# A change to a kernel

A Trainium2 kernel in Tile. Each change is traced through the code before it is run; then its result is given, and at the end why.

## The inputs

From the reference program:

~~~python
D_MODEL = 1024
BATCH = 1
SEQ = 256
DEPTH = 2
GRID_W = 64
CTX_LEN = 256
CHUNK = 64
N_MIXERS = 2
RET_HEADS = 4
RET_QK = D_MODEL
RET_V = 2 * D_MODEL
RET_DK = RET_QK // RET_HEADS
RET_DV = RET_V // RET_HEADS
RET_IN = 2 * RET_QK + 2 * RET_V
GLA_HEADS = 4
GLA_K = D_MODEL // 2
GLA_V = D_MODEL
GLA_DK = GLA_K // GLA_HEADS
GLA_DV = GLA_V // GLA_HEADS
GLA_GATE_RANK = 16
GLA_TAU = 16.0
GLA_IN = 2 * GLA_K + 2 * GLA_V + 2 * GLA_GATE_RANK
D_FF = ((8 * D_MODEL // 3 + 255) // 256) * 256
N_EXPERTS = 8
TOP_K = 2
D_FF_EXPERT = 7 * D_MODEL // 2
ROPE_BASE = 10000.0
EPS = 1e-6
N_RET = (DEPTH + 1) // 2
N_GLA = DEPTH // 2
kernel_name = 'hybrid_retention_gla_moe_prefix_dit'
_drawn_inputs = setup_inputs
def setup_inputs(seed: int = 0) -> dict:
    key = jax.random.key(seed)
    keys = iter(jax.random.split(key, 32))
    f32 = jnp.float32
    d = D_MODEL
    def nrm(shape, scale):
        return jax.random.normal(next(keys), shape, f32) * scale
    base_decay = jnp.log(-jnp.log1p(-(2.0 ** (-5.0 - jnp.arange(RET_HEADS, dtype=f32)))))
    return {
        'x': nrm((BATCH, SEQ, d), 1.0),
        'c': nrm((BATCH, d), 1.0),
        'ctx': nrm((BATCH, CTX_LEN, d), 1.0),
        'c_ctx': nrm((d,), 1.0),
        'ada_w': nrm((DEPTH, d, 6 * d), 0.5 * d ** -0.5),
        'ada_b': nrm((DEPTH, 6 * d), 0.02),
        'norm_mix_g': 1.0 + nrm((DEPTH, d), 0.02),
        'norm_ffn_g': 1.0 + nrm((DEPTH, d), 0.02),
        'final_g': 1.0 + nrm((d,), 0.02),
        'ret_w_in': nrm((N_RET, d, RET_IN), d ** -0.5),
        'ret_log_decay': base_decay[None, None, :] + nrm((N_RET, 2, RET_HEADS), 0.1),
        'ret_gn_w': 1.0 + nrm((N_RET, RET_V), 0.02),
        'ret_gn_b': nrm((N_RET, RET_V), 0.02),
        'ret_w_out': nrm((N_RET, RET_V, d), RET_V ** -0.5),
        'gla_w_in': nrm((N_GLA, d, GLA_IN), d ** -0.5),
        'gla_w_gate_up': nrm((N_GLA, 2, GLA_GATE_RANK, GLA_K), GLA_GATE_RANK ** -0.5),
        'gla_b_gate': nrm((N_GLA, 2, GLA_K), 0.1),
        'gla_norm_g': 1.0 + nrm((N_GLA, GLA_V), 0.02),
        'gla_w_out': nrm((N_GLA, GLA_V, d), GLA_V ** -0.5),
        'ffn_w_gate': nrm((N_RET, d, D_FF), d ** -0.5),
        'ffn_w_up': nrm((N_RET, d, D_FF), d ** -0.5),
        'ffn_w_down': nrm((N_RET, D_FF, d), D_FF ** -0.5),
        'moe_w_router': nrm((N_GLA, d, N_EXPERTS), d ** -0.5),
        'moe_w_gate': nrm((N_GLA, N_EXPERTS, d, D_FF_EXPERT), d ** -0.5),
        'moe_w_up': nrm((N_GLA, N_EXPERTS, d, D_FF_EXPERT), d ** -0.5),
        'moe_w_down': nrm((N_GLA, N_EXPERTS, D_FF_EXPERT, d), D_FF_EXPERT ** -0.5),
    }
def setup_inputs(seed=0):
    import zlib
    import numpy as np
    out = dict(_drawn_inputs(seed))
    spreads = {}
    factors = {'norm_mix_g': 3.826,
     'norm_ffn_g': 4.301,
     'final_g': 3.003,
     'ret_gn_w': 8.0,
     'ret_gn_b': 8.0,
     'gla_b_gate': 5.438,
     'gla_norm_g': 8.0}
    for name, (base, spread) in spreads.items():
        noise = np.random.default_rng([zlib.crc32(name.encode()), seed]).standard_normal(out[name].shape)
        drawn = base * np.exp(spread * noise) if base else spread * noise
        out[name] = jnp.asarray(drawn.astype(out[name].dtype))
    for name, factor in factors.items():
        out[name] = (out[name] * factor).astype(out[name].dtype)
    return out
~~~

## The kernel

This version passes the check below. Parts that the changes do not touch are left out, as marked.

~~~python
from contextlib import ExitStack
import concourse.bass as bass
import concourse.tile as tile
from concourse import mybir
from concourse._compat import with_exitstack
F32 = mybir.dt.float32
F32R = mybir.dt.float32r
AF = mybir.ActivationFunctionType
OP = mybir.AluOpType
P = 128
D = 1024
KT = D // P
NTOK = 512
DFF = 2816
EPS = 1e-6
STREAMS = ((0, slice(256, 512)), (1, slice(0, 256)))
@with_exitstack
def tile_hybrid(ctx: ExitStack, tc: tile.TileContext, a, out, stages=("ret", "ffn", "gla", "moe"), dbg=None):
    nc = tc.nc
    dbg = dbg or {}
    cp = ctx.enter_context(tc.tile_pool(name="cp", bufs=1))
    wp = ctx.enter_context(tc.tile_pool(name="wp", bufs=3))
    def wraw(src):
        raw = wp.tile([P, 2048], F32, tag="raw", name="raw", bufs=4)
        k = src.shape[1]
        v = raw[:, :k * src.shape[2]].rearrange("p (k n) -> p k n", k=k)
        nc.sync.dma_start(v, src)
        return v
    def wsplit(src):
        raw = wraw(src)
        k = src.shape[1]
        hi = wp.tile([P, 2048], F32R, tag="whi", name="whi")[:, :k * src.shape[2]].rearrange("p (k n) -> p k n", k=k)
        lo = wp.tile([P, 2048], F32R, tag="wlo", name="wlo")[:, :k * src.shape[2]].rearrange("p (k n) -> p k n", k=k)
        nc.scalar.copy(hi, raw)
        nc.vector.tensor_sub(lo, raw, hi.bitcast(F32))
        return hi, lo
    def rows(w, r0, nr, c0, ncol):
        return w[r0:r0 + nr, c0:c0 + ncol].rearrange("(k p) n -> p k n", p=P)
    def mm3(ps, lh, ll, rh, rl, first, last):
        nc.tensor.matmul(ps, lh, rh, start=first, stop=False)
        nc.tensor.matmul(ps, lh, rl, start=False, stop=False)
        nc.tensor.matmul(ps, ll, rh, start=False, stop=last)
    base = cp.tile([P, 258], F32, name="base")
    vec = cp.tile([P, 128], F32, name="vec")
# ... lines 45 to 53 left out
    adab = cp.tile([96, 128], F32, name="adab")
    nc.scalar.dma_start(adab, a["ada_b"].rearrange("l (r p) -> (l r) p", p=P))
    ident = base[:, 0:128]
    selb = base[:, 128:256]
    sel2 = base[:, 256:258]
    ones = cp.tile([P, P], F32, name="ones")
    nc.vector.memset(ones, 1.0 / D)
    epsc = cp.tile([P, 1], F32, name="epsc")
    nc.vector.memset(epsc, EPS)
    act = ExitStack()
    ap = act.enter_context(tc.tile_pool(name="ap", bufs=1, side="right", reuse_waits="tile"))
    xT = ap.tile([P, KT, NTOK], F32, name="xT")
    hh = ap.tile([P, KT, NTOK], F32R, name="hh")
    hl = ap.tile([P, KT, NTOK], F32R, name="hl")
    vecT = cp.tile([P, 128], F32, name="vecT")
    adabT = cp.tile([P, 96], F32, name="adabT")
    cT = cp.tile([P, KT, 32], F32, name="cT")
    nc.vector.memset(cT, 0.0)
    mods = [cp.tile([P, 48, 2], F32, name=f"mod{i}") for i in range(2)]
    tp = ctx.enter_context(tc.tile_pool(name="tp", bufs=3))
    one1 = cp.tile([1, P], F32, name="one1")
    nc.vector.memset(one1, 1.0)
    state = {}
    def new_ps(name="ps", bufs=6, tag="ps"):
        return state["pp"].tile([P, 512], F32, tag=tag, name=name, bufs=bufs)
    def gain(layer, which, base_col):
        A = cp.tile([P, KT, 2], F32, name=f"A{layer}{which}")
        g = vecT[:, base_col:base_col + 8].unsqueeze(2).to_broadcast([P, KT, 2])
        sc = mods[layer][:, which * 24 + 8:which * 24 + 16, :]
        nc.vector.scalar_tensor_tensor(A, sc, 1.0, g, OP.add, OP.mult)
        return A
    def ada_chunk(layer, c, row=None):
        ps = new_ps("psada")
        for hf in range(2):
# ... lines 88 to 91 left out
        part = tp.tile([P, 512], F32, tag="sq", name="part")
# ... lines 93 to 101 left out
    def gate_row(c):
        def row(part):
            cs = slice((c - 10) * 512, (c - 9) * 512)
            ps = new_ps("psrow")
            abrow = tp.tile([P, 512], F32, tag="sq", name="abrow")[0:1, :]
            nc.scalar.dma_start(abrow, a["ada_b"][1:2, c * 512:c * 512 + 512])
            nc.tensor.matmul(ps, selb, part, start=True, stop=False)
            nc.tensor.matmul(ps, one1, abrow, start=False, stop=True)
            nc.scalar.copy(state["g2b"][:, cs], ps)
        return row
    def rstd_from(ps, n):
        w = wp.tile([P, 2048], F32, tag="raw", name="nrm", bufs=4)
        t, r, u = (w[:, i * NTOK:i * NTOK + n] for i in range(3))
        nc.scalar.activation(t, ps, AF.Sqrt, bias=epsc)
        nc.vector.reciprocal(r, t)
        nc.vector.scalar_tensor_tensor(u, ps, EPS, r, OP.add, OP.mult)
        nc.vector.tensor_tensor(u, u, r, OP.mult)
        nc.vector.tensor_scalar(u, u, -0.5, 1.5, OP.mult, OP.add)
        nc.vector.tensor_tensor(r, r, u, OP.mult)
        return r
    def norm(layer, which, A, streams):
# ... lines 123 to 125 left out
        ps = new_ps("psms")
        for kt in range(KT):
            sq = tp.tile([P, NTOK], F32, tag="sq", name="sq")
# ... lines 129 to 131 left out
        for kt in range(KT):
            tmp = tp.tile([P, NTOK], F32, tag="sq", name="tmp")
            for s, sl in streams:
                B = mods[layer][:, which * 24 + kt, s:s + 1]
# ... lines 136 to 140 left out
    def add_gated(mt, ps, layer, which, streams, off=0):
        for s, sl in streams:
            g = mods[layer][:, which * 24 + 16 + mt, s:s + 1]
            nc.vector.scalar_tensor_tensor(xT[:, mt, sl], ps[:, sl.start - off:sl.stop - off], g, xT[:, mt, sl],
                                           OP.mult, OP.add)
    with ExitStack() as ph:
        state["pp"] = ph.enter_context(tc.tile_pool(name="pp", bufs=8, space=bass.MemoryType.PSUM))
        ctxt = wraw(a["ctx"][0].rearrange("(t p) n -> p t n", p=P))
        latt = wraw(a["x"][0].rearrange("(t p) n -> p t n", p=P))
        ps = new_ps("psv")
# ... lines 151 to 153 left out
        for kt in range(KT):
# ... lines 155 to 159 left out
        ps = new_ps("psv2")
# ... lines 161 to 166 left out
        A = gain(0, 0, 16)
        if "ret" in stages:
# ... lines 169 to 172 left out
            A = gain(0, 1, 32)
            norm(0, 1, A, STREAMS)
            ffn(tc, nc, a, locals(), new_ps, wsplit, rows, mm3, add_gated)
        if "gla" in stages:
# ... lines 177 to 181 left out
            A = gain(1, 0, 24)
# ... lines 183 to 189 left out
        if "moe" in stages:
            if "xT_in2" in dbg:
                nc.sync.dma_start(xT, dbg["xT_in2"])
            gp = ctx.enter_context(tc.tile_pool(name="g2p", bufs=1, reuse_waits="tile"))
            g2b = state["g2b"] = gp.tile([P, D], F32, name="g2b")
            for c in (10, 11):
                ada_chunk(1, c, gate_row(c))
            A = gain(1, 1, 40)
# ... lines 198 to 201 left out
def retention(tc, nc, a, env, new_ps, wsplit, wraw, rows, mm3, add_gated, ada_chunk):
    hh, hl, vecT, ident, cp, tp, epsc = (env[k] for k in ("hh", "hl", "vecT", "ident", "cp", "tp", "epsc"))
    w_in = a["ret_w_in"][0]
    w_out = a["ret_w_out"][0]
    with ExitStack() as ph:
        rp = ph.enter_context(tc.tile_pool(name="rp", bufs=1, reuse_waits="tile"))
        rope = rp.tile([P, 2, 2, 256], F32, name="rope")
        nc.scalar.dma_start(rope, a["k_rope"])
        ld = rp.tile([P, 2, 4], F32, name="ld")
        nc.scalar.dma_start(ld, a["ret_log_decay"][0].unsqueeze(0).to_broadcast([P, 2, 4]))
        lg = rp.tile([P, 2, 4], F32, name="lg")
        nc.scalar.activation(lg, ld, AF.Exp)
        nc.vector.tensor_scalar(lg, lg, -1.0, None, OP.mult)
        lg256 = rp.tile([P, 2, 4], F32, name="lg256")
        nc.vector.tensor_scalar(lg256, lg, 256.0, None, OP.mult)
        def mask(h):
            tab = wraw(a["k_ret"])
            dm = rp.tile([P, 384], F32, tag="dm", name="dm")
            cm = rp.tile([P, 384], F32, tag="cm", name="cm")
            e = [tp.tile([P, NTOK], F32, tag="sq", name=f"e{i}")[:, :384] for i in range(2)]
# ... lines 222 to 227 left out
            e = [tp.tile([P, NTOK], F32, tag="sq", name=f"x{i}")[:, :384] for i in range(2)]
            nc.scalar.activation(e[0], tab[:, 0, :], AF.Exp, scale=f, bias=lg256[:, 0, h:h + 1])
            nb = rp.tile([P, 1], F32, tag="nb", name="nb")
# ... lines 231 to 236 left out
        def qk_proj(h):
            res = []
            for which, c0 in (("q", h * 256), ("k", 3072 + h * 256)):
                wh, wl = wsplit(rows(w_in, 0, D, c0, 256))
                t = rp.tile([P, 2, NTOK], F32, tag="t" + which, name="t" + which)
                for dt in range(2):
# ... lines 243 to 247 left out
                    sw = rp.tile([P, 256], F32, tag="sw", name="sw")
# ... lines 249 to 255 left out
        def scores(qT, kT, dm, cm):
            pc = rp.tile([P, 2, NTOK], F32, tag="pc", name="pc")
            pl = rp.tile([P, 2, 256], F32, tag="pl", name="pl")
# ... lines 259 to 272 left out
        def v_proj(h):
            v = rp.tile([P, 4, 512], F32, tag="v", name="v")
# ... lines 275 to 285 left out
        def pv(pc, pl, v):
            o = rp.tile([P, 4, 512], F32, tag="o", name="o")
            for tt in range(4):
# ... lines 289 to 294 left out
                st = rp.tile([P, 6], F32, tag="st", name="st", bufs=2)
                mv = rp.tile([P, 2], F32, tag="mv", name="mv", bufs=2)
# ... lines 297 to 299 left out
                w = rp.tile([P, 4], F32, tag="w4", name="w4", bufs=2)
# ... lines 301 to 309 left out
        def g_proj(h):
            g = rp.tile([P, 4, NTOK], F32, tag="g", name="g")
            for hf in range(2):
                wh, wl = wsplit(rows(w_in, 0, D, 1024 + h * 512 + hf * 256, 256))
                for m in range(2):
                    ps = new_ps()
                    ms = slice(m * 128, m * 128 + 128)
                    for kt in range(KT):
                        mm3(ps, wh[:, kt, ms], wl[:, kt, ms], hh[:, kt, :], hl[:, kt, :], kt == 0, kt == KT - 1)
                    nc.scalar.activation(g[:, hf * 2 + m, :], ps, AF.Silu)
            return g
        def gated(h, o, g):
            oh = rp.tile([P, 4, NTOK], F32R, tag="oh", name="oh")
            ol = rp.tile([P, 4, NTOK], F32R, tag="ol", name="ol")
            for ft in range(4):
# ... lines 325 to 327 left out
                u = tp.tile([P, NTOK], F32, tag="sq", name="u")
# ... lines 329 to 334 left out
        def out_proj(h, oh, ol):
            ws = [wsplit(rows(w_out, h * 512 + hf * 256, 256, 0, D)) for hf in range(2)]
            for mt in range(KT):
                ps = new_ps()
                ms = slice(mt * 128, mt * 128 + 128)
                for ft in range(4):
                    wh, wl = ws[ft // 2]
                    mm3(ps, wh[:, ft % 2, ms], wl[:, ft % 2, ms], oh[:, ft, :], ol[:, ft, :], ft == 0, ft == 3)
                add_gated(mt, ps, 0, 0, STREAMS)
# ... lines 344 to 360 left out
def ffn(tc, nc, a, env, new_ps, wsplit, rows, mm3, add_gated):
    ada_chunk = env["ada_chunk"]
    hh, hl, tp = (env[k] for k in ("hh", "hl", "tp"))
    wg, wu, wd = (a["ffn_w_" + n][0] for n in ("gate", "up", "down"))
    with ExitStack() as ph:
        fp = ph.enter_context(tc.tile_pool(name="fp", bufs=2, reuse_waits="tile"))
        def up(c):
            gh, gl = wsplit(rows(wg, 0, D, c * 256, 256))
            uh, ul = wsplit(rows(wu, 0, D, c * 256, 256))
            ah = fp.tile([P, 2, NTOK], F32R, tag="ah", name="ah")
            al = fp.tile([P, 2, NTOK], F32R, tag="al", name="al")
            for m in range(2):
                ms = slice(m * 128, m * 128 + 128)
                pg, pu = new_ps(), new_ps()
                for ps, wh, wl in ((pg, gh, gl), (pu, uh, ul)):
                    for kt in range(KT):
                        mm3(ps, wh[:, kt, ms], wl[:, kt, ms], hh[:, kt, :], hl[:, kt, :], kt == 0, kt == KT - 1)
                t = tp.tile([P, NTOK], F32, tag="sq", name="t")
                nc.scalar.activation(t, pg, AF.Silu)
                nc.vector.tensor_tensor(t, t, pu, OP.mult)
                nc.scalar.copy(ah[:, m, :], t)
                nc.vector.tensor_sub(al[:, m, :], t, ah[:, m, :].bitcast(F32))
            return ah, al
        def down(c, ah, al):
            wh, wl = wsplit(rows(wd, c * 256, 256, 0, D))
            for mt in range(KT):
                ps = new_ps()
                ms = slice(mt * 128, mt * 128 + 128)
                for ft in range(2):
                    mm3(ps, wh[:, ft, ms], wl[:, ft, ms], ah[:, ft, :], al[:, ft, :], ft == 0, ft == 1)
                add_gated(mt, ps, 0, 1, STREAMS)
        prev = None
# ... lines 393 to 400 left out
def gla(tc, nc, a, env, new_ps, wsplit, rows, mm3, add_gated):
    hh, hl, tp, vecT, ident, epsc = (env[k] for k in ("hh", "hl", "tp", "vecT", "ident", "epsc"))
    wp = env["wp"]
    w_in, w_out = a["gla_w_in"][0], a["gla_w_out"][0]
    lat = slice(256, 512)
    H = 4
    with ExitStack() as ph:
        gp = ph.enter_context(tc.tile_pool(name="gp", bufs=1, reuse_waits="tile"))
        masks = gp.tile([P, 7, 128], mybir.dt.uint8, name="masks")
        q, kl, b, c, sf, pb = (gp.tile([P, H, 256], F32, name=n) for n in ("q", "kl", "b", "c", "sf", "pb"))
        v_tiles, r_tiles = (gp.tile([P, 4, 512], F32, name="v"), gp.tile([P, 4, 256], F32, name="r"))
        gb_stack = ExitStack()
        gb = gb_stack.enter_context(tc.tile_pool(name="gb", bufs=1, reuse_waits="tile"))
        lvl = wp.tile([P, 2048], F32, tag="raw", name="lvl", bufs=4)[:, :896]
        nc.gpsimd.dma_start(lvl, a["k_lvl"])
        nc.gpsimd.tensor_copy(masks.rearrange("p l t -> p (l t)"), lvl)
        kc = gb.tile([P, H, 256], F32, name="kc")
        L = gb.tile([P, 2, H, NTOK], F32, name="L")
        wup = gb.tile([33, 2, 512], F32, name="wup")
# ... lines 420 to 423 left out
        one = gb.tile([P, 256], F32, name="one")
        nc.gpsimd.memset(one, 1.0)
        aT = gb.tile([33, NTOK], F32, name="aT")
        nc.gpsimd.memset(aT[32:33, :], 1.0)
        wh, wl = wsplit(rows(w_in, 0, D, 3072, 32))
        ps = new_ps()
        for kt in range(KT):
            mm3(ps[0:32, :], wh[:, kt, :], wl[:, kt, :], hh[:, kt, :], hl[:, kt, :], kt == 0, kt == KT - 1)
        nc.vector.tensor_copy(aT[0:32, :], ps[0:32, :])
        def gate_z(d):
            for h in range(H):
                ps = new_ps()
                nc.tensor.matmul(ps, wup[:, d, h * 128:(h + 1) * 128], aT, start=True, stop=True)
                e = tp.tile([P, NTOK], F32, tag="sq", name="e")
                nc.scalar.activation(e, ps, AF.Abs)
                nc.scalar.activation(e, e, AF.Exp, scale=-1.0)
                nc.scalar.activation(e, e, AF.Ln, bias=1.0)
                nc.vector.scalar_tensor_tensor(L[:, d, h, :], ps, 0.0, e, OP.min, OP.subtract)
        def k_proj(p):
            wh, wl = wsplit(rows(w_in, 0, D, 1536 + p * 256, 256))
            for m in range(2):
                ps = new_ps()
                ms = slice(m * 128, m * 128 + 128)
                for kt in range(KT):
                    mm3(ps, wh[:, kt, ms], wl[:, kt, ms], hh[:, kt, :], hl[:, kt, :], kt == 0, kt == KT - 1)
                nc.scalar.copy(kc[:, 2 * p + m, :], ps[:, 0:256])
                nc.scalar.copy(kl[:, 2 * p + m, :], ps[:, lat])
        def q_proj(p):
            wh, wl = wsplit(rows(w_in, 0, D, p * 256, 256))
            ps = new_ps()
            for m in range(2):
                ms = slice(m * 128, m * 128 + 128)
                for kt in range(KT):
                    mm3(ps[:, m * 256:m * 256 + 256], wh[:, kt, ms], wl[:, kt, ms], hh[:, kt, lat], hl[:, kt, lat],
                        kt == 0, kt == KT - 1)
            nc.scalar.activation(q[:, 2 * p:2 * p + 2, :].rearrange("p h t -> p (h t)"), ps, AF.Copy, scale=128 ** -0.5)
        def expmul(x, e, m):
            nc.scalar.activation(x, e, AF.Exp, scale=1.0 / 16.0)
            nc.vector.tensor_tensor(x, x, m, OP.mult)
        def cumulate():
# ... lines 464 to 466 left out
            for h in range(H):
                f, r = L[:, 0, h, :], L[:, 1, h, :]
                scan(b[:, h, :], one, f[:, lat], 0.0, OP.mult, OP.add)
                scan(c[:, h, :][:, ::-1], one, r[:, lat][:, ::-1], 0.0, OP.mult, OP.add)
            for h in range(H):
                f, r = L[:, 0, h, :], L[:, 1, h, :]
                scan(sf[:, h, 0:255][:, ::-1], one[:, 0:255], f[:, 1:256][:, ::-1], 0.0, OP.mult, OP.add)
                scan(pb[:, h, 1:256], one[:, 0:255], r[:, 0:255], 0.0, OP.mult, OP.add)
            for t in (sf, pb):
                expmul(t, t, kc)
        def scores(p):
            hs = slice(2 * p, 2 * p + 2)
            qp, kp, bp, cp_ = q[:, hs, :], kl[:, hs, :], b[:, hs, :], c[:, hs, :]
            pd = gc.tile([P, 2, 2, 128], F32, tag="pd", name="pd")
            po = gc.tile([P, 2, 2, 128], F32, tag="po", name="po")
            pc = gc.tile([P, 2, 2, 256], F32, tag="pc", name="pc")
            ps = new_ps()
            psv = ps.rearrange("p (h j t) -> p h j t", h=2, j=2)
            for h in range(2):
                for jt in range(2):
                    js = slice(jt * 128, jt * 128 + 128)
                    nc.tensor.matmul(psv[:, h, jt, :], kp[:, h, js], qp[:, h, js], start=True, stop=True)
            nc.scalar.activation(pd.rearrange("p h j t -> p (h j t)"), ps, AF.Copy, scale=2.0)
            for lv, s in enumerate((128, 64, 32, 16, 8, 4, 2, 1)):
                dq = gc.tile([P, 2, 256], F32, tag="dq", name="dq", bufs=2)
                dk = gc.tile([P, 2, 256], F32, tag="dk", name="dk", bufs=2)
                def blk(t):
                    return t.rearrange("p h (n u s) -> p (h n) u s", u=2, s=s)
                B, C, Q, K = blk(bp), blk(cp_), blk(dq), blk(dk)
                n = 256 // s
# ... lines 497 to 506 left out
                for h in range(2):
                    for jt in range(2):
                        it = 1 - jt if s == 128 else jt
                        nc.tensor.matmul(psv[:, h, jt, :], dk[:, h, jt * 128:jt * 128 + 128],
                                         dq[:, h, it * 128:it * 128 + 128], start=True, stop=True)
                if s == 128:
                    nc.scalar.copy(po.rearrange("p h j t -> p (h j t)"), ps)
                else:
                    nc.vector.copy_predicated(pd.rearrange("p h j t -> p (h j) t"),
                                              masks[:, lv - 1, :].unsqueeze(1).to_broadcast([P, 4, 128]),
# ... lines 517 to 519 left out
            for h in range(2):
                ps = new_ps()
                for jt in range(2):
                    js = slice(jt * 128, jt * 128 + 128)
                    o = ps[:, jt * 256:jt * 256 + 256]
                    nc.tensor.matmul(o, sf[:, 2 * p + h, js], bp[:, h, :], start=True, stop=False)
                    nc.tensor.matmul(o, pb[:, 2 * p + h, js], cp_[:, h, :], start=False, stop=True)
                nc.scalar.copy(pc[:, h, :, :].rearrange("p j t -> p (j t)"), ps)
            return pd, po, pc
        def v_proj(p):
            v = v_tiles
            pss = [new_ps() for _ in range(4)]
            for hf in range(2):
                wh, wl = wsplit(rows(w_in, hf * 512, 512, 2048 + p * 512, 512))
                for k in range(4):
                    kt = hf * 4 + k
                    for tt in range(4):
                        ts = slice(tt * 128, tt * 128 + 128)
                        mm3(pss[tt], hh[:, kt, ts], hl[:, kt, ts], wh[:, k, :], wl[:, k, :], kt == 0, kt == KT - 1)
            for tt in range(4):
                nc.scalar.copy(v[:, tt, :], pss[tt])
            return v
        def r_proj(p):
            r = r_tiles
            for hf in range(2):
                wh, wl = wsplit(rows(w_in, 0, D, 512 + p * 512 + hf * 256, 256))
                ps = new_ps()
                for m in range(2):
                    ms = slice(m * 128, m * 128 + 128)
                    for kt in range(KT):
                        mm3(ps[:, m * 256:m * 256 + 256], wh[:, kt, ms], wl[:, kt, ms], hh[:, kt, lat], hl[:, kt, lat],
                            kt == 0, kt == KT - 1)
                nc.scalar.activation(r[:, 2 * hf:2 * hf + 2, :].rearrange("p m t -> p (m t)"), ps, AF.Silu)
            return r
        def pv(pd, po, pc, v):
            o = gc.tile([P, 2, 2, 256], F32, tag="o", name="o")
            ss = gc.tile([P, 4], F32, tag="ss", name="ss")
            for it in range(2):
                ps = new_ps()
                ts = slice(it * 128, it * 128 + 128)
                for h in range(2):
                    src = [(pc[:, h, jt, ts], jt) for jt in range(2)]
                    src += [((pd if jt == it else po)[:, h, jt, :], 2 + jt) for jt in range(2)]
                    for n, (l, j) in enumerate(src):
                        nc.tensor.matmul(ps[:, h * 256:h * 256 + 256], l, v[:, j, h * 256:h * 256 + 256],
                                         start=n == 0, stop=n == 3)
                for h in range(2):
                    nc.scalar.copy(o[:, it, h, :], ps[:, h * 256:h * 256 + 256])
                    sq = tp.tile([P, NTOK], F32, tag="sq", name="sq")
                    nc.scalar.activation(sq[:, :256], ps[:, h * 256:h * 256 + 256], AF.Square,
                                         accum_out=ss[:, it * 2 + h:it * 2 + h + 1])
            t = gc.tile([P, 4], F32, tag="t4", name="t")
            r = gc.tile([P, 4], F32, tag="r4", name="r")
            u = gc.tile([P, 4], F32, tag="u4", name="u")
            nc.vector.tensor_scalar(ss, ss, 1.0 / 256.0, EPS, OP.mult, OP.add)
            nc.scalar.activation(t, ss, AF.Sqrt)
            nc.vector.reciprocal(r, t)
            nc.vector.tensor_tensor(u, ss, r, OP.mult)
            nc.vector.tensor_tensor(u, u, r, OP.mult)
            nc.vector.tensor_scalar(u, u, -0.5, 1.5, OP.mult, OP.add)
            nc.vector.tensor_tensor(r, r, u, OP.mult)
            ov = o.rearrange("p i h t -> p (i h) t")
            nc.vector.tensor_tensor(ov, ov, r.unsqueeze(2).to_broadcast([P, 4, 256]), OP.mult)
            return o
        def out_proj(p, o, r):
            oh = gc.tile([P, 4, 256], F32R, tag="oh", name="oh")
            ol = gc.tile([P, 4, 256], F32R, tag="ol", name="ol")
            for h in range(2):
                ps = new_ps()
                u = tp.tile([P, NTOK], F32, tag="sq", name="u")
                for m in range(2):
                    for it in range(2):
                        nc.tensor.transpose(ps[:, m * 256 + it * 128:m * 256 + it * 128 + 128],
                                            o[:, it, h, m * 128:m * 128 + 128], ident)
                    ft = 2 * h + m
                    i = 80 + 4 * p + ft
                    nc.vector.scalar_tensor_tensor(u[:, m * 256:m * 256 + 256], ps[:, m * 256:m * 256 + 256],
                                                   vecT[:, i:i + 1], r[:, ft, :], OP.mult, OP.mult)
                uv = u.rearrange("p (m t) -> p m t", m=2)
                nc.scalar.copy(oh[:, 2 * h:2 * h + 2, :], uv)
                nc.vector.tensor_sub(ol[:, 2 * h:2 * h + 2, :], uv, oh[:, 2 * h:2 * h + 2, :].bitcast(F32))
            ws = [wsplit(rows(w_out, p * 512 + hf * 256, 256, 0, D)) for hf in range(2)]
            for mt in range(KT):
                ps = new_ps()
                ms = slice(mt * 128, mt * 128 + 128)
                for ft in range(4):
                    wh, wl = ws[ft // 2]
# ... lines 607 to 616 left out
        gc = ph.enter_context(tc.tile_pool(name="gc", bufs=1, reuse_waits="tile"))
# ... lines 618 to 623 left out
def moe(tc, nc, a, out, env, new_ps, wsplit, rows, mm3):
    hh, hl, xT, tp, cp, ident, epsc, g2b = (env[k] for k in ("hh", "hl", "xT", "tp", "cp", "ident", "epsc", "g2b"))
    E, FE, FC = 8, 3584, 512
    NC = FE // FC
    lat = slice(256, 512)
    wr, wg, wu, wd = (a["moe_w_" + n][0] for n in ("router", "gate", "up", "down"))
    def sel(w, e):
        return w[e] if isinstance(e, int) else w[bass.ds(e, 1), :, :].rearrange("e k n -> (e k) n")
    with ExitStack() as ph:
        mp = ph.enter_context(tc.tile_pool(name="mp", bufs=1, reuse_waits="tile"))
        km = mp.tile([P, 320], F32, name="km")
        nc.scalar.dma_start(km, a["k_moe"])
        upper, iota, tri = km[:, 0:128], km[:, 128:256], km[:, 256:320].rearrange("p (e f) -> p e f", e=E)
        one = mp.tile([P, P], F32, name="one")
        nc.vector.memset(one, 1.0)
        fg = mp.tile([P, D], F32, name="fg")
        nc.scalar.dma_start(fg, a["final_g"].unsqueeze(0).to_broadcast([P, D]))
        wrt = mp.tile([P, KT, E], F32, name="wrt")
        nc.scalar.dma_start(wrt, wr.rearrange("(k p) e -> p k e", p=P))
        wrh = mp.tile([P, KT, E], F32R, name="wrh")
        wrl = mp.tile([P, KT, E], F32R, name="wrl")
        nc.scalar.copy(wrh, wrt)
        nc.vector.tensor_sub(wrl, wrt, wrh.bitcast(F32))
        ps = new_ps()
        for kt in range(KT):
            mm3(ps[0:E, 0:256], wrh[:, kt, :], wrl[:, kt, :], hh[:, kt, lat], hl[:, kt, lat], kt == 0, kt == KT - 1)
        lgT = mp.tile([E, 256], F32, name="lgT")
        nc.vector.tensor_copy(lgT, ps[0:E, 0:256])
        lg = mp.tile([P, 2, E], F32, name="lg")
        ps = new_ps()
        for tt in range(2):
            nc.tensor.transpose(ps[:, tt * E:tt * E + E], lgT[:, tt * 128:tt * 128 + 128], ident[:E, :E])
        nc.vector.tensor_copy(lg.rearrange("p t e -> p (t e)"), ps[:, 0:2 * E])
        gt = mp.tile([P, 2, E, E], F32, name="gt")
        eq = mp.tile([P, 2, E, E], F32, name="eq")
        selm = mp.tile([P, 2, E], F32, name="selm")
        gate = mp.tile([P, 2, E], F32, name="gate")
        mx = mp.tile([P, 2], F32, name="mx")
        for tt in range(2):
            other = lg[:, tt, :].unsqueeze(1).to_broadcast([P, E, E])
            mine = lg[:, tt, :].unsqueeze(2).to_broadcast([P, E, E])
            nc.vector.tensor_tensor(gt[:, tt], other, mine, OP.is_gt)
            nc.vector.tensor_tensor(eq[:, tt], other, mine, OP.is_equal)
            nc.vector.tensor_tensor(eq[:, tt], eq[:, tt], tri, OP.mult)
        nc.vector.tensor_tensor(gt, gt, eq, OP.add)
        nc.vector.tensor_reduce(selm, gt, mybir.AxisListType.X, OP.add)
        nc.vector.tensor_scalar(selm, selm, 1.5, None, OP.is_lt)
        nc.vector.tensor_reduce(mx, lg, mybir.AxisListType.X, OP.max)
        nc.vector.tensor_tensor(gate, lg, mx.unsqueeze(2).to_broadcast([P, 2, E]), OP.subtract)
        nc.scalar.activation(gate, gate, AF.Exp)
        nc.vector.tensor_tensor(gate, gate, selm, OP.mult)
        nc.vector.tensor_reduce(mx, gate, mybir.AxisListType.X, OP.add)
        nc.vector.reciprocal(mx, mx)
        nc.vector.tensor_tensor(gate, gate, mx.unsqueeze(2).to_broadcast([P, 2, E]), OP.mult)
        pos = mp.tile([P, 2, E], F32, name="pos")
        ps = new_ps()
        nc.tensor.matmul(ps[:, 0:8], upper, selm[:, 0, :], start=True, stop=True)
        nc.tensor.matmul(ps[:, 8:16], one, selm[:, 0, :], start=True, stop=False)
        nc.tensor.matmul(ps[:, 8:16], upper, selm[:, 1, :], start=False, stop=True)
        nc.tensor.matmul(ps[:, 16:24], one, selm[:, 0, :], start=True, stop=False)
        nc.tensor.matmul(ps[:, 16:24], one, selm[:, 1, :], start=False, stop=True)
        pv = pos.rearrange("p t e -> p (t e)")
        nc.vector.scalar_tensor_tensor(pv, ps[:, 0:16], 1.0, selm.rearrange("p t e -> p (t e)"), OP.add, OP.mult)
        nc.vector.tensor_scalar(pv, pv, -1.0, None, OP.add)
        cmax = mp.tile([1, 1], F32, name="cmax")
        cint = mp.tile([1, 1], mybir.dt.int32, name="cint")
        nc.vector.tensor_reduce(cmax, ps[0:1, 16:24], mybir.AxisListType.X, OP.max)
        nc.vector.tensor_copy(cint, cmax)
        xl = mp.tile([P, 2, D], F32, name="xl")
        th = mp.tile([P, 2, D], F32R, name="th")
        tl = mp.tile([P, 2, D], F32R, name="tl")
        for src, dst in ((hh, th), (hl, tl), (xT, xl)):
            for tt in range(2):
                for q in range(2):
                    ps = new_ps()
                    for k in range(4):
                        s = src[:, q * 4 + k, 256 + tt * 128:384 + tt * 128]
                        nc.tensor.transpose(ps[:, k * 128:k * 128 + 128], s if src is xT else s.bitcast(F32), ident)
                    nc.any.tensor_copy(dst[:, tt, q * 512:q * 512 + 512], ps)
        env["act"].close()
        xp = ph.enter_context(tc.tile_pool(name="xp", bufs=2, reuse_waits="tile"))
        def gather(p_col, g_col, n):
            G = xp.tile([P, 2, n, P], F32R, tag="G", name="G")
            GT = xp.tile([P, n, 2, P], F32R, tag="GT", name="GT")
            gs = xp.tile([P, n], F32, tag="gs", name="gs")
            xh = xp.tile([P, KT, n, P], F32R, tag="xh", name="xh")
            xw = xp.tile([P, KT, n, P], F32R, tag="xw", name="xw")
            for tt in range(2):
                for e in range(n):
                    nc.vector.tensor_scalar(G[:, tt, e, :], iota, p_col(tt, e), None, OP.is_equal)
            ps = new_ps()
            for e in range(n):
                for tt in range(2):
                    nc.tensor.matmul(ps[:, e:e + 1], G[:, tt, e, :].bitcast(F32), g_col(tt, e), start=tt == 0, stop=tt == 1)
            nc.vector.tensor_copy(gs, ps[:, 0:n])
            ps = new_ps()
            for e in range(n):
                for tt in range(2):
                    c = (e * 2 + tt) * 128
                    nc.tensor.transpose(ps[:, c:c + 128], G[:, tt, e, :].bitcast(F32), ident)
            nc.vector.tensor_copy(GT.rearrange("p e t s -> p (e t s)"), ps[:, 0:n * 256])
            for kt in range(KT):
                ps = new_ps()
                ks = slice(kt * 128, kt * 128 + 128)
                w = n * 128
                for o, src in ((0, th), (w, tl)):
                    for tt in range(2):
                        nc.tensor.matmul(ps[:, o:o + w], src[:, tt, ks], G[:, tt].rearrange("p e s -> p (e s)"),
                                         start=tt == 0, stop=tt == 1)
                nc.scalar.copy(xh[:, kt].rearrange("p e s -> p (e s)"), ps[:, 0:w])
                nc.vector.tensor_copy(xw[:, kt].rearrange("p e s -> p (e s)"), ps[:, w:2 * w])
            return [(xh[:, :, e, :], xw[:, :, e, :], gs[:, e:e + 1], GT[:, e]) for e in range(n)]
        def up(e, c, xh, xw):
            pg, pu = new_ps(), new_ps()
            for w, ps in ((wg, pg), (wu, pu)):
                for hf in range(2):
                    wh, wl = wsplit(rows(sel(w, e), hf * 512, 512, c * FC, FC))
                    for k in range(4):
                        kt = hf * 4 + k
                        mm3(ps, xh[:, kt, :], xw[:, kt, :], wh[:, k, :], wl[:, k, :], kt == 0, kt == KT - 1)
            t = tp.tile([P, NTOK], F32, tag="sq", name="t")
            nc.scalar.activation(t, pg, AF.Silu)
            nc.vector.tensor_tensor(t, t, pu, OP.mult)
            return t
        def down(e, c, t, y):
            ps = new_ps()
            for k in range(4):
                nc.tensor.transpose(ps[:, k * 128:k * 128 + 128], t[:, k * 128:k * 128 + 128], ident)
            ah = xp.tile([P, 4, P], F32R, tag="ah", name="ah")
            al = xp.tile([P, 4, P], F32R, tag="al", name="al")
            pv = ps.rearrange("p (k s) -> p k s", k=4)
            nc.scalar.copy(ah, pv)
            nc.vector.tensor_sub(al, pv, ah.bitcast(F32))
            for hf in range(2):
                wh, wl = wsplit(rows(sel(wd, e), c * FC + hf * 256, 256, 0, D))
                for k in range(2):
                    ft = hf * 2 + k
                    for nh in range(2):
                        ns = slice(nh * 512, nh * 512 + 512)
                        mm3(y[nh], ah[:, ft, :], al[:, ft, :], wh[:, k, ns], wl[:, k, ns],
                            c == 0 and ft == 0, c == NC - 1 and ft == 3)
        def scatter(y, gs, GT):
            yh = xp.tile([P, D], F32R, tag="yh", name="yh", bufs=1)
            yl = xp.tile([P, D], F32R, tag="yl", name="yl", bufs=1)
            for nh in range(2):
                ns = slice(nh * 512, nh * 512 + 512)
                t = tp.tile([P, NTOK], F32, tag="sq", name="t")
                nc.vector.scalar_tensor_tensor(t, y[nh], gs, g2b[:, ns], OP.mult, OP.mult)
                nc.scalar.copy(yh[:, ns], t)
                nc.vector.tensor_sub(yl[:, ns], t, yh[:, ns].bitcast(F32))
            for tt in range(2):
                for nh in range(2):
                    ns = slice(nh * 512, nh * 512 + 512)
                    ps = new_ps()
                    nc.tensor.matmul(ps, GT[:, tt, :], yh[:, ns], start=True, stop=False)
                    nc.tensor.matmul(ps, GT[:, tt, :], yl[:, ns], start=False, stop=True)
                    nc.vector.tensor_tensor(xl[:, tt, ns], xl[:, tt, ns], ps, OP.add)
        def new_y():
            return [new_ps("y", 2, "y") for _ in range(2)]
        ex = []
        prev = None
        for e in range(E):
            if e % 2 == 0:
                ex += gather(lambda tt, i: pos[:, tt, e + i:e + i + 1], lambda tt, i: gate[:, tt, e + i:e + i + 1], 2)
            y = None
            for c in range(NC):
                t = up(e, c, ex[e][0], ex[e][1])
                if prev is not None:
                    pe, pc, pt, py = prev
                    if pc == 0:
                        py = new_y()
                    down(pe, pc, pt, py)
                    if pc == NC - 1:
                        scatter(py, ex[pe][2], ex[pe][3])
                    y = py if pe == e else None
                prev = (e, c, t, y)
        down(E - 1, NC - 1, prev[2], prev[3])
        scatter(prev[3], ex[E - 1][2], ex[E - 1][3])
        many = nc.values_load(cint[0:1, 0:1], min_val=0, max_val=256)
        with tc.If(many > 128):
            nc.vector.tensor_scalar(pos, pos, -128.0, None, OP.add)
            with tc.For_i(0, E, 1) as e:
                x, xlo, gs, GT = gather(lambda tt, i: pos[:, tt, 0:1], lambda tt, i: gate[:, tt, 0:1], 1)[0]
                y = new_y()
                for c in range(NC):
                    down(e, c, up(e, c, x, xlo), y)
                scatter(y, gs, GT)
                for t in (pos, gate):
                    r = mp.tile([P, 2, E], F32, tag="rot", name="rot")
                    nc.vector.tensor_copy(r[:, :, 0:E - 1], t[:, :, 1:E])
                    nc.vector.tensor_copy(r[:, :, E - 1:E], t[:, :, 0:1])
                    nc.vector.tensor_copy(t, r)
        ss = mp.tile([P, 2], F32, name="ss")
        w = mp.tile([P, 3, 2], F32, name="w")
        for tt in range(2):
            sq = xp.tile([P, D], F32, tag="fin", name="sq")
            nc.scalar.activation(sq, xl[:, tt, :], AF.Square, accum_out=ss[:, tt:tt + 1])
        t, r, u = (w[:, i, :] for i in range(3))
        nc.vector.tensor_scalar(ss, ss, 1.0 / D, EPS, OP.mult, OP.add)
        nc.scalar.activation(t, ss, AF.Sqrt)
        nc.vector.reciprocal(r, t)
        nc.vector.tensor_tensor(u, ss, r, OP.mult)
        nc.vector.tensor_tensor(u, u, r, OP.mult)
        nc.vector.tensor_scalar(u, u, -0.5, 1.5, OP.mult, OP.add)
        nc.vector.tensor_tensor(r, r, u, OP.mult)
        for tt in range(2):
            o = xp.tile([P, D], F32, tag="fin", name="o")
            nc.vector.scalar_tensor_tensor(o, xl[:, tt, :], r[:, tt:tt + 1], fg, OP.mult, OP.mult)
            nc.sync.dma_start(out[0, tt * 128:tt * 128 + 128, :], o)
_INS = ['x', 'c', 'ctx', 'c_ctx', 'ada_w', 'ada_b', 'norm_mix_g', 'norm_ffn_g', 'final_g',
# ... lines 834 to 837 left out
def constants():
# ... lines 839 to 842 left out
    for g in range(4):
        base[32 * g, 128:256] = 1.0
        for s in range(2):
            base[32 * g + s, 256 + s] = 1.0
    pos = np.arange(256)
    p = np.arange(P)
    freq = (f(10000.0) ** (-(np.arange(64, dtype=f)) / f(64))).astype(f)
    rope = np.zeros((P, 2, 2, 256), f)
    for dt, t in enumerate((pos // 64, pos % 64)):
        ang = (t.astype(f)[None, :] * freq[p % 64][:, None]).astype(f)
        rope[:, 0, dt] = np.cos(ang)
        rope[:, 1, dt] = np.sin(ang) * np.where(p < 64, -1.0, 1.0)[:, None]
    rel = (np.arange(384) - 128)[None, :] - p[:, None]
    tab = np.zeros((P, 5, 384), f)
    tab[:, 0] = rel
# ... lines 858 to 862 left out
    km[:, 0:128] = np.triu(np.ones((P, P)), 1)
    km[:, 128:256] = np.arange(P)[None, :]
    km[:, 256:320] = (np.arange(8)[None, :] < np.arange(8)[:, None]).reshape(64)
    j, i = np.arange(P)[:, None], np.arange(P)[None, :]
    lvl = np.zeros((P, 7, 128), f)
    for n, w in enumerate((64, 32, 16, 8, 4, 2, 1)):
        lvl[:, n] = (j // (2 * w) == i // (2 * w)) & (j // w != i // w)
    return {"k_moe": km, "k_lvl": lvl.reshape(P, 896), "k_base": base, "k_rope": rope, "k_ret": tab}
def kernel(**inputs):
    import numpy as np
    import concourse.bacc as bacc
    from concourse.bass_utils import run_bass_kernel_spmd
    nc = bacc.Bacc("TRN2", target_bir_lowering=False, num_devices=1)
    arrays, args = {}, {}
    for name, v in {**{n: inputs[n] for n in _INS}, **constants()}.items():
        v = np.ascontiguousarray(v)
        arrays[f"in_{name}_dram"] = v
        args[name] = nc.dram_tensor(f"in_{name}_dram", v.shape, mybir.dt.from_np(v.dtype), kind="ExternalInput").ap()
    o = nc.dram_tensor("out_0_dram", (1, 256, 1024), F32, kind="ExternalOutput").ap()
    with tile.TileContext(nc) as tc:
        tile_hybrid(tc, args, o)
    r = run_bass_kernel_spmd(nc, [arrays], core_ids=[0])
    return r.results[0]["out_0_dram"]
~~~

## The check

Each version is built for the chip and then run in the instruction-level simulator with its race detector on. The run must end, and the outputs must be finite and agree with the reference within bounds. A version can fail by a data race, a semaphore race, a deadlock, NaN or inf, wrong values, a read of memory that it has not written, or a refusal by the build. The simulator fills memory that was never written with NaN and refuses most reads of bytes that still belong to an earlier tile. Tile gives a tile its slot at its first write; tiles of one tag take their slots in the order in which the code first writes them, while other ready work may be reordered; a deadlock over slots is found when the kernel is built.

## Change 1, to the kernel above

~~~diff
--- before.py
+++ after.py
@@ -708,44 +708,54 @@
             gs = xp.tile([P, n], F32, tag="gs", name="gs")
             xh = xp.tile([P, KT, n, P], F32R, tag="xh", name="xh")
             xw = xp.tile([P, KT, n, P], F32R, tag="xw", name="xw")
-            for tt in range(2):
+            w = n * 128
+            def onehot():
+                for tt in range(2):
+                    for e in range(n):
+                        nc.vector.tensor_scalar(G[:, tt, e, :], iota, p_col(tt, e), None, OP.is_equal)
+            def turned():
+                ps = new_ps()
                 for e in range(n):
-                    nc.vector.tensor_scalar(G[:, tt, e, :], iota, p_col(tt, e), None, OP.is_equal)
-            ps = new_ps()
-            for e in range(n):
-                for tt in range(2):
-                    nc.tensor.matmul(ps[:, e:e + 1], G[:, tt, e, :].bitcast(F32), g_col(tt, e), start=tt == 0, stop=tt == 1)
-            nc.vector.tensor_copy(gs, ps[:, 0:n])
-            ps = new_ps()
-            for e in range(n):
-                for tt in range(2):
-                    c = (e * 2 + tt) * 128
-                    nc.tensor.transpose(ps[:, c:c + 128], G[:, tt, e, :].bitcast(F32), ident)
-            nc.vector.tensor_copy(GT.rearrange("p e t s -> p (e t s)"), ps[:, 0:n * 256])
-            for kt in range(KT):
+                    for tt in range(2):
+                        nc.tensor.matmul(ps[:, e:e + 1], G[:, tt, e, :].bitcast(F32), g_col(tt, e),
+                                         start=tt == 0, stop=tt == 1)
+                nc.vector.tensor_copy(gs, ps[:, 0:n])
+                ps = new_ps()
+                for e in range(n):
+                    for tt in range(2):
+                        c = (e * 2 + tt) * 128
+                        nc.tensor.transpose(ps[:, c:c + 128], G[:, tt, e, :].bitcast(F32), ident)
+                nc.scalar.copy(GT.rearrange("p e t s -> p (e t s)"), ps[:, 0:n * 256])
+            def piece(kt):
                 ps = new_ps()
                 ks = slice(kt * 128, kt * 128 + 128)
-                w = n * 128
                 for o, src in ((0, th), (w, tl)):
                     for tt in range(2):
                         nc.tensor.matmul(ps[:, o:o + w], src[:, tt, ks], G[:, tt].rearrange("p e s -> p (e s)"),
                                          start=tt == 0, stop=tt == 1)
                 nc.scalar.copy(xh[:, kt].rearrange("p e s -> p (e s)"), ps[:, 0:w])
-                nc.vector.tensor_copy(xw[:, kt].rearrange("p e s -> p (e s)"), ps[:, w:2 * w])
-            return [(xh[:, :, e, :], xw[:, :, e, :], gs[:, e:e + 1], GT[:, e]) for e in range(n)]
-        def up(e, c, xh, xw):
-            pg, pu = new_ps(), new_ps()
-            for w, ps in ((wg, pg), (wu, pu)):
+                nc.scalar.copy(xw[:, kt].rearrange("p e s -> p (e s)"), ps[:, w:2 * w])
+            pieces = [onehot, turned] + [lambda kt=kt: piece(kt) for kt in range(KT)]
+            return pieces, [(xh[:, :, e, :], xw[:, :, e, :], gs[:, e:e + 1], GT[:, e]) for e in range(n)]
+        def up(e, c, xh, xw, mid=()):
+            pss = []
+            for w in (wg, wu):
+                ps = new_ps()
                 for hf in range(2):
                     wh, wl = wsplit(rows(sel(w, e), hf * 512, 512, c * FC, FC))
                     for k in range(4):
                         kt = hf * 4 + k
                         mm3(ps, xh[:, kt, :], xw[:, kt, :], wh[:, k, :], wl[:, k, :], kt == 0, kt == KT - 1)
-            t = tp.tile([P, NTOK], F32, tag="sq", name="t")
-            nc.scalar.activation(t, pg, AF.Silu)
-            nc.vector.tensor_tensor(t, t, pu, OP.mult)
+                    if mid and w is wg and hf == 0:
+                        mid[0]()
+                pss.append(ps)
+                t = tp.tile([P, NTOK], F32, tag="sq", name="t") if w is wg else t
+                if w is wg:
+                    nc.scalar.activation(t, ps, AF.Silu)
+                else:
+                    nc.vector.tensor_tensor(t, t, ps, OP.mult)
             return t
-        def down(e, c, t, y):
+        def turn(t):
             ps = new_ps()
             for k in range(4):
                 nc.tensor.transpose(ps[:, k * 128:k * 128 + 128], t[:, k * 128:k * 128 + 128], ident)
@@ -754,6 +764,8 @@
             pv = ps.rearrange("p (k s) -> p k s", k=4)
             nc.scalar.copy(ah, pv)
             nc.vector.tensor_sub(al, pv, ah.bitcast(F32))
+            return ah, al
+        def down(e, c, ah, al, y):
             for hf in range(2):
                 wh, wl = wsplit(rows(sel(wd, e), c * FC + hf * 256, 256, 0, D))
                 for k in range(2):
@@ -762,7 +774,7 @@
                         ns = slice(nh * 512, nh * 512 + 512)
                         mm3(y[nh], ah[:, ft, :], al[:, ft, :], wh[:, k, ns], wl[:, k, ns],
                             c == 0 and ft == 0, c == NC - 1 and ft == 3)
-        def scatter(y, gs, GT):
+        def scale(y, gs):
             yh = xp.tile([P, D], F32R, tag="yh", name="yh", bufs=1)
             yl = xp.tile([P, D], F32R, tag="yl", name="yl", bufs=1)
             for nh in range(2):
@@ -771,43 +783,66 @@
                 nc.vector.scalar_tensor_tensor(t, y[nh], gs, g2b[:, ns], OP.mult, OP.mult)
                 nc.scalar.copy(yh[:, ns], t)
                 nc.vector.tensor_sub(yl[:, ns], t, yh[:, ns].bitcast(F32))
-            for tt in range(2):
-                for nh in range(2):
-                    ns = slice(nh * 512, nh * 512 + 512)
-                    ps = new_ps()
-                    nc.tensor.matmul(ps, GT[:, tt, :], yh[:, ns], start=True, stop=False)
-                    nc.tensor.matmul(ps, GT[:, tt, :], yl[:, ns], start=False, stop=True)
-                    nc.vector.tensor_tensor(xl[:, tt, ns], xl[:, tt, ns], ps, OP.add)
+            return yh, yl
+        def scatter(GT, ys, tt, nh):
+            ns = slice(nh * 512, nh * 512 + 512)
+            ps = new_ps()
+            nc.tensor.matmul(ps, GT[:, tt, :], ys[0][:, ns], start=True, stop=False)
+            nc.tensor.matmul(ps, GT[:, tt, :], ys[1][:, ns], start=False, stop=True)
+            nc.vector.tensor_tensor(xl[:, tt, ns], xl[:, tt, ns], ps, OP.add)
         def new_y():
             return [new_ps("y", 2, "y") for _ in range(2)]
-        ex = []
-        prev = None
-        for e in range(E):
-            if e % 2 == 0:
-                ex += gather(lambda tt, i: pos[:, tt, e + i:e + i + 1], lambda tt, i: gate[:, tt, e + i:e + i + 1], 2)
-            y = None
-            for c in range(NC):
+        ex = {}
+        todo = []
+        def scattered(e, y):
+            ys = scale(y, ex[e][2])
+            return [lambda tt=tt, nh=nh: scatter(ex[e][3], ys, tt, nh) for tt in range(2) for nh in range(2)]
+        def gathered(e):
+            pieces, res = gather(lambda tt, i: pos[:, tt, e + i:e + i + 1], lambda tt, i: gate[:, tt, e + i:e + i + 1], 2)
+            for i in range(2):
+                ex[e + i] = res[i]
+            return pieces
+        for p in gathered(0):
+            p()
+        items = [(e, c) for e in range(E) for c in range(NC)]
+        prev, y = None, None
+        for e, c in items:
+            if e % 2 == 0 and c == 0:
+                while todo:
+                    todo.pop(0)()
+            if e % 2 == 1 and c == 1 and e + 1 < E:
+                todo += gathered(e + 1)
+            if prev is None:
                 t = up(e, c, ex[e][0], ex[e][1])
-                if prev is not None:
-                    pe, pc, pt, py = prev
-                    if pc == 0:
-                        py = new_y()
-                    down(pe, pc, pt, py)
-                    if pc == NC - 1:
-                        scatter(py, ex[pe][2], ex[pe][3])
-                    y = py if pe == e else None
-                prev = (e, c, t, y)
-        down(E - 1, NC - 1, prev[2], prev[3])
-        scatter(prev[3], ex[E - 1][2], ex[E - 1][3])
+            else:
+                pe, pc, pt = prev
+                box = []
+                t = up(e, c, ex[e][0], ex[e][1], [lambda: box.extend(turn(pt))])
+                for _ in range(-(-len(todo) // max(1, NC - c))):
+                    todo.pop(0)()
+                if pc == 0:
+                    y = new_y()
+                down(pe, pc, *box, y)
+                if pc == NC - 1:
+                    todo = scattered(pe, y) + todo
+            prev = (e, c, t)
+        down(E - 1, NC - 1, *turn(prev[2]), y)
+        for p in todo + scattered(E - 1, y):
+            p()
         many = nc.values_load(cint[0:1, 0:1], min_val=0, max_val=256)
         with tc.If(many > 128):
             nc.vector.tensor_scalar(pos, pos, -128.0, None, OP.add)
             with tc.For_i(0, E, 1) as e:
-                x, xlo, gs, GT = gather(lambda tt, i: pos[:, tt, 0:1], lambda tt, i: gate[:, tt, 0:1], 1)[0]
+                pieces, res = gather(lambda tt, i: pos[:, tt, 0:1], lambda tt, i: gate[:, tt, 0:1], 1)
+                for p in pieces:
+                    p()
+                x, xlo, gs, GT = res[0]
                 y = new_y()
                 for c in range(NC):
-                    down(e, c, up(e, c, x, xlo), y)
-                scatter(y, gs, GT)
+                    down(e, c, *turn(up(e, c, x, xlo)), y)
+                ys = scale(y, gs)
+                for i in range(4):
+                    scatter(GT, ys, i // 2, i % 2)
                 for t in (pos, gate):
                     r = mp.tile([P, 2, E], F32, tag="rot", name="rot")
                     nc.vector.tensor_copy(r[:, :, 0:E - 1], t[:, :, 1:E])
~~~

### Trace

1. The hunks, in order.
 - `gather`: the one-hot build, the `gs`/`GT` part and the eight `xh`/`xw` parts become closures `onehot`, `turned` and `piece(kt)`. The copies to `GT` and `xw` move from VectorE to ScalarE. The return value becomes `(pieces, res)`. Tags: G, GT, gs, xh, xw (xp, bufs 2) and ps.
 - `up`: one `new_ps()` per weight, an optional `mid` call after the first half of `wg`, and Silu before the `wu` matmuls. Tags: ps, sq.
 - `down` splits into `turn` (ps, ah, al) and `down(e, c, ah, al, y)`.
 - `scatter` splits into `scale` (yh, yl with bufs 1; sq) and a per-(tt, nh) `scatter` (ps, xl).
 - The main loop becomes a flat list of 56 items with a queue `todo`; `ex` becomes a dict.
 - The `For_i` body calls the split functions in order.

2. Operands of the moved copies. `nc.scalar.copy(GT..., ps[:, 0:n * 256])` reads 512 fp32 of one bank and writes SBUF as F32R. ScalarE may read PSUM and write SBUF, and `wsplit` already writes F32R by `nc.scalar.copy(hi, raw)`. GT holds zeros and ones, so its values are exact. `xw` holds one selected row of `tl` per slot, rounded to F32R as its dtype asks. Both copies in `piece` now run on one engine, so that bank has one reader engine, and Tile orders PE against it.

3. Do late-run closures see the right variables? `gathered(e)` takes `e` as its own parameter, so its `pos[:, tt, e + i:...]` lambdas keep that value when the outer `e` moves on. `lambda kt=kt: piece(kt)` binds kt by default argument. In `gather`, `w = n * 128` is assigned before the closures, and nothing in that function rebinds it; the `w` of `up` and the later `w = mp.tile` are other scopes. `scattered(e, y)` binds `ys` per call, and `ex[e][3]` never gets another value for that key. `lambda: box.extend(turn(pt))` runs inside the same iteration's `up`. No stale binding exists.

4. Does `mid` run exactly once? Its test, `if mid and w is wg and hf == 0`, sits in the hf loop after the k loop, so it fires once. `box` then holds `ah, al`, and `down(pe, pc, *box, y)` supplies five arguments. With `mid=()` it is skipped, at (0,0) and in `For_i`. `t` is created on the `wg` trip and reused on the `wu` trip.

5. The queue by hand, NC = 7.
 - At c=1, pc=0 and `new_y()` runs.
 - e=1, c=0: prev is (0,6); down, then todo = 4 scatters of expert 0.
 - e=1, c=1: `gathered(2)` adds 10, making 14. Pops: ceil(14/6)=3, leaving 11; 11/5 gives 3, leaving 8; 8/4 gives 2, leaving 6; then 2, 2, 2. It is empty after c=6.
 - e=2, c=0: nothing to flush. `up(2,0)` reads xh/xw whose pieces were all emitted. Afterwards 4 scatters of expert 1 enter; one pops at each of c=1..4.
 - e=3 and e=5 repeat the count of e=1. At e=7, `e + 1 < E` is false, so only expert 6's 4 scatters run.
 So every xh, xw, gs and GT write is issued before its first read, also for `scale(y, ex[e][2])`. A read of unwritten memory does not arise here.

6. Could yh/yl with one slot lock up? A new `yh` first written while an older one still had unissued readers would wait on a release that comes later in the code. `scale` runs for expert 0 at (1,0), expert 1 at (2,0), expert 2 at (3,0). By step 5 the older scatters have all been popped by c=6 at the latest. For expert 7, the last `scale` runs while evaluating `todo + scattered(E - 1, y)`, before the loop over p. todo holds no scatter of expert 6 then; it drained at (7,4). Closed by the count.

7. The two-slot tags. Pair 2 (experts 4, 5) takes the slots of pair 0 and first writes them at e=3, c=1 or later. Pair 0's last readers: xh/xw in `up(1,6)`; gs in `scale` at (2,0); GT in expert 1's scatters, done at (2,4). All come earlier in the code. Pair 3 against pair 1 has the same spacing. Slices are taken by `return pieces, [(xh[:, :, e, :], ...)]` before the first write; `wsplit` also slices its tiles before writing, so an AP needs no slot.

8. The sq tag, three slots. `t_n` is written after `mid` has issued `turn(t_{n-1})`, since Silu follows both halves of `wg`. Until the next `turn`, live sq tiles are `t_n` and, at pc=6, two from `scale`. The fourth, `t_{n+1}`, comes after `turn(t_n)` in code order. Does `turn` itself need sq? It does not: it writes ps, ah and al. No cycle arises. ah/al have two slots, and each pair is read by the `down` of its own iteration.

9. PSUM: 6 ps + 2 y = 8 banks. In `up` a live `wg` bank is joined by `turn`'s bank, then by the `wu` bank; each scatter and each `piece(kt)` uses one bank and empties it at once, and `turned` uses two. Does the interleaved `turn` disturb the half-done `wg` accumulation? The Trainium skill's PSUM page says a `first_mm` matmul clears the bits of the whole 2 KiB bank, and only that one; `turn` has its own tile, so the `wg` bits survive. Inside `piece`, the `tl` group starts after the `th` group in the same bank is complete, and cleared bits leave its data.

10. y across iterations. `y = new_y()` at pc=0, for example (1,1); the same `y` serves pc=1..6, the last at (2,0), where `scale` reads it. The next `new_y()` writes at (2,1), after those reads. For expert 7, y is made at (7,1), and the closing `down(E - 1, NC - 1, *turn(prev[2]), y)` uses it with c=6, ft=3 giving `last`. Start is `c == 0 and ft == 0` per bank. All seven chunks accumulate once.

11. Values and the dynamic branch. Every (tt, nh) adds into xl once per expert. `pos` is changed only inside `If`, after the last queued piece. In `For_i` the pieces run at once, then `*turn(up(...))`, `scale` and four scatters with (i//2, i%2), the full set. No semaphore is hand-written; Tile makes them from these accesses. SBUF tile shapes and tags are unchanged, so no growth arises.

12. Forecast. No fault was found. The riskiest new access is the delayed scatter read of single-slot yh/yl against the next `scale`; the ceil-count pops, emptying by c=6, close it. The version should pass, with a remaining small doubt about the scheduler's slot decisions.

Verdict before the run: it passes the check (chance of passing: 90 in 100).

### Result

The version passed the check.

## Why change 1 passed

A near version read memory that it had not written, or went out of bounds:

~~~text
RuntimeError: Attempt to read data for sbuf tensor xh_8575 (id: 889) accessed memory that's potentially conflicting with
  - oh_7120 (line 585, id: 661)
~~~

From that version to this one:

~~~diff
--- before.py
+++ after.py
@@ -808,4 +808,7 @@
         prev, y = None, None
         for e, c in items:
+            if e % 2 == 0 and c == 0:
+                while todo:
+                    todo.pop(0)()
             if e % 2 == 1 and c == 1 and e + 1 < E:
                 todo += gathered(e + 1)
@@ -816,7 +819,6 @@
                 box = []
                 t = up(e, c, ex[e][0], ex[e][1], [lambda: box.extend(turn(pt))])
-                for _ in range(2):
-                    if todo:
-                        todo.pop(0)()
+                for _ in range(-(-len(todo) // max(1, NC - c))):
+                    todo.pop(0)()
                 if pc == 0:
                     y = new_y()
~~~

The change could most easily break at `up(2,0)`, which reads `xh` and `xw` of the new pair for all eight `kt`, after their writes were spread through a queue. The deciding rule, from the check's statement, is that a tile's bytes must be written before a read: the simulator refuses most reads of bytes that still belong to an earlier tile.

At (1,1) the queue holds 4 scatters plus 10 pieces, 14 entries, and six items remain before `up(2,0)`. The near version popped two per item, 12 in all, so `piece(6)` and `piece(7)` were still queued. `up(2,0)` then read `xh[:, 6]` and `xh[:, 7]` unwritten. The message fits: `xh_8575` over memory of `oh_7120`, a name that the GLA code uses. It names no expert; likely this is the second pair, first to use the tag's second slot.

Here `range(-(-len(todo) // max(1, NC - c)))` pops 3, 3, 2, 2, 2, 2, which is 14, so nothing is left at (2,0). `while todo:` before `up` guards the same point; by this count it finds the queue empty on every even expert. Either line alone would close it by the count (not run).

On a chip. No chip run of this version is shown, and a pass in the simulator leaves that open.

The trace in hindsight. The forecast was right. Step 5 decided it: 14 entries, popped 3, 3, 2, 2, 2, 2, so all writes of `xh` and `xw` are issued before `up(2,0)`. The recount agrees, also for experts 3 and 5 and for the four scatters of expert 6, drained by (7,4).

Step 12 ranks the delayed `yh`/`yl` readers as riskiest, while the near version broke on `xh`; the same ceil-count line covers both. The pass settles step 12's doubt about slot decisions for this build and simulator only. The verdict used no left-out line.

To carry over. When a producer is cut into queued pieces drained between loop items, count entries added against pops before the first consumer, and look for a drain that empties the queue at that point whatever the count.
